# A change to a kernel

A Trainium2 kernel in raw Bass. Each change is traced through the code before it is run; then its result is given, and at the end why.

## The inputs

From the reference program:

~~~python
D_MODEL = 1024
BATCH = 1
SEQ = 512
DEPTH = 1
DEC_BATCH = 8
DEC_SEQ = 4
PAST_LEN = 4096
PAGE_SIZE = 128
MLA_HEADS = 8
QK_NOPE_DIM = 64
QK_ROPE_DIM = 32
V_HEAD_DIM = 64
Q_LORA_RANK = 384
KV_LORA_RANK = 256
KV_CACHE_DIM = KV_LORA_RANK + QK_ROPE_DIM
ROPE_THETA = 10000.0
MLA_SCALE = (QK_NOPE_DIM + QK_ROPE_DIM) ** -0.5
Q_BLOCK = 128
LRU_WIDTH = D_MODEL // 2
LRU_BLOCKS = 8
LRU_BLOCK_DIM = LRU_WIDTH // LRU_BLOCKS
LRU_C = 8.0
CONV_WIDTH = 4
MIX_OUT = MLA_HEADS * V_HEAD_DIM + LRU_WIDTH
IN_PROJ_DIM = Q_LORA_RANK + KV_LORA_RANK + QK_ROPE_DIM + 2 * LRU_WIDTH
IN_SPLITS = (Q_LORA_RANK, Q_LORA_RANK + KV_LORA_RANK, Q_LORA_RANK + KV_LORA_RANK + QK_ROPE_DIM,
             Q_LORA_RANK + KV_LORA_RANK + QK_ROPE_DIM + LRU_WIDTH)
N_MEM = 256
MEM_HEADS = 4
MEM_HEAD_DIM = D_MODEL // MEM_HEADS
D_FF = 4 * D_MODEL
EPS = 1e-6
F32 = jnp.float32
kernel_name = "hybrid_mla_rglru_memory_decode_step"
~~~

The reference program's inputs, by name, type and shape:

~~~text
x_prompt: float32 [1, 512, 1024]
x_sample: float32 [8, 4, 1024]
cache_mla: float32 [1, 320, 128, 288]
cache_mem_k: float32 [1, 8, 256, 4, 256]
cache_mem_v: float32 [1, 8, 256, 4, 256]
state_lru_h: float32 [1, 8, 512]
state_conv: float32 [1, 8, 3, 512]
page_table: int32 [8, 32]
mem_prompt: float32 [1, 256, 1024]
norm_mix_g: float32 [1, 1024]
w_in: float32 [1, 1024, 1696]
q_norm_g: float32 [1, 384]
w_q_up: float32 [1, 384, 768]
kv_norm_g: float32 [1, 256]
w_uk: float32 [1, 256, 8, 64]
w_uv: float32 [1, 256, 8, 64]
conv_w: float32 [1, 4, 512]
conv_b: float32 [1, 512]
lru_w_a: float32 [1, 8, 64, 64]
lru_b_a: float32 [1, 512]
lru_w_x: float32 [1, 8, 64, 64]
lru_b_x: float32 [1, 512]
lru_lambda: float32 [1, 512]
w_out: float32 [1, 1024, 1024]
norm_mem_g: float32 [1, 1024]
mem_norm_g: float32 [1, 1024]
w_mem_q: float32 [1, 1024, 1024]
w_mem_k: float32 [1, 1024, 1024]
w_mem_v: float32 [1, 1024, 1024]
w_mem_o: float32 [1, 1024, 1024]
norm_mlp_g: float32 [1, 1024]
w_up: float32 [1, 1024, 4096]
w_down: float32 [1, 4096, 1024]
final_norm_g: float32 [1024]
~~~

## The kernel

This version passes the check below. Parts that the changes do not touch are left out, as marked.

~~~python
import concourse.bass as bass
from concourse import mybir
from contextlib import ExitStack
F32 = mybir.dt.float32
F32R = mybir.dt.float32r
I32 = mybir.dt.int32
U32 = mybir.dt.uint32
ALU = mybir.AluOpType
ACT = mybir.ActivationFunctionType
AX = mybir.AxisListType.X
D, TP, BD, TD = 1024, 512, 8, 4
TS = BD * TD
T = TP + TS
HALF = T // 2
KD = D // 128
PAGES, PAGE, POOL = 32, 128, 320
H, DN, DR, DV = 8, 64, 32, 64
# ... lines 18 to 28 left out
A_N = 4 * H
# ... lines 30 to 41 left out
T_IN, T_MK, T_MV, T_QU, T_UV, T_UK = 0, 14, 22, 30, 36, 40
# ... lines 43 to 50 left out
ORDER = (2, 3, 1, 0)
# ... lines 52 to 59 left out
def build(nc, x_prompt, x_sample, cache_mla, cache_mem_k, cache_mem_v, state_lru_h, state_conv, page_table,
# ... lines 61 to 67 left out
    with ctx:
        def sem(name):
            return ctx.enter_context(nc.semaphore(name))
        base = (nc.sbuf_base + 63) // 64 * 64
        top = [base]
        def at(name, shape, dt, offset):
            return nc.alloc_sbuf_tensor_at(name, shape, dt, offset=offset)
# ... lines 75 to 82 left out
        ident = keep("ident", [128, 128])
# ... lines 84 to 98 left out
        act_hi = keep("act_hi", [128, KD, T], F32R)
        act_lo = keep("act_lo", [128, KD, T], F32R)
        W0 = top[0]
# ... lines 102 to 135 left out
        vecrow = at("vecrow", [128, 128], F32, Q0)
# ... lines 137 to 141 left out
        R0 = Q0 + 17408
# ... lines 143 to 155 left out
        Kb = at("Kb", [128, 4, TP], F32, M0)
        vn = at("vn", [128, 4, 512], F32, M0 + 8192)
# ... lines 158 to 163 stand in the diff
        qln = at("qln", [128, 2, CR], F32, P0 + 28672)
        pn = at("pn", [128, 2, 32], F32, R0 + 3456)
# ... lines 166 to 174 left out
        ps = [at("ps0", [128, 512], F32, M0 + 50112), at("ps1", [128, 512], F32, R0)]
# ... lines 176 to 206 left out
        gps = ctx.enter_context(nc.psum_tensor("gps", [128, 4, 512], F32))
        aux = ctx.enter_context(nc.psum_tensor("aux", [128, 4, 512], F32))
        ident_in, const_in, vec_in, side_in = sem("ident_in"), sem("const_in"), sem("vec_in"), sem("side_in")
        x_in = [sem(f"x_in{i}") for i in range(5)]
        mem_in = sem("mem_in")
        raw_in = [sem(f"raw_in{i}") for i in range(2)]
        raw_rest = [sem(f"raw_rest{i}") for i in range(2)]
        w_ready, pool_step, w_half, w_hi = sem("w_ready"), sem("pool_step"), sem("w_half"), sem("w_hi")
        tile_done = sem("tile_done")
# ... lines 216 to 240 stand in the diff
        idx_ok = sem("idx_ok")
        new_pe, new_dve, new_act = sem("new_pe"), sem("new_dve"), sem("new_act")
# ... lines 243 to 249 stand in the diff
                                     "hi", "lo"))
        res_ok = sem("res_ok")
        mlp_r, mlp_sq, mlp_hi, mlp_lo = sem("mlp_relu"), sem("mlp_sq"), sem("mlp_hi"), sem("mlp_lo")
        y_T, y_a, y_d, y_out = sem("y_T"), sem("y_a"), sem("y_d"), sem("y_out")
# ... lines 254 to 278 left out
        def _(sp):
# ... lines 280 to 355 left out
            sp.wait_ge(at_lo, 4)
# ... lines 357 to 368 left out
            for i in range(2, 8):
                load_unit(U_OUT + i, wout_v[:, :, 128 * i:128 * i + 128], 1024)
# ... lines 371 to 377 stand in the diff
                if i == 4:
# ... lines 379 to 403 left out
        def _(pool):
# ... lines 405 to 407 left out
            def split(slot, n, k, first_raw, used):
# ... lines 409 to 414 left out
                nc.gpsimd.tensor_tensor(wlo[:, slot, 0:n], wraw[:, slot, 0:n], whi[:, slot, 0:n].bitcast(F32),
                                        ALU.subtract).then_inc(w_ready, 1)
            def split_first():
                pool.wait_ge(raw_in[0], 16)
                for z in range(2):
# ... lines 420 to 423 left out
                    nc.gpsimd.tensor_tensor(wlo[:, 0, part], wraw[:, 0, part], whi[:, 0, part].bitcast(F32),
                                            ALU.subtract).then_inc((w_half, w_ready)[z], 1)
            def split_rest(u):
                slot = u % 2
                pool.wait_ge(raw_in[slot], 16 * (u // 2 + 1))
                for z in range(2):
                    part = slice(512 * z, 512 * z + 512)
                    pool.wait_ge(w_hi, 2 * (u - U_MK) + z + 1)
                    ins = nc.gpsimd.tensor_tensor(wlo[:, slot, part], wraw[:, slot, part],
                                                  whi[:, slot, part].bitcast(F32), ALU.subtract)
                    ins.then_inc((w_half, w_ready)[z], 1)
            def gather(n):
# ... lines 436 to 458 stand in the diff
                if U_MK <= u < U_QU:
# ... lines 460 to 464 left out
                if u == 2:
                    pool.wait_ge(ident_in, 32)
                    pool.wait_ge(nx_var, 3)
                    for i in range(5):
                        w = 128 if i < 4 else TS
                        nc.gpsimd.tensor_scalar(dg[0:w, i, 0:w], ident[0:w, 0:w], rsx[0:w, i:i + 1], 1.0, ALU.mult,
# ... lines 471 to 477 stand in the diff
            def free_tile(t):
                if t >= 2:
                    pe.wait_ge(tile_free[t % 2], t // 2)
# ... lines 481 to 507 left out
            def gates(w):
                if w == 0:
                    pe.wait_ge(side_in, 64)
                    pe.wait_ge(mn_lo, KD)
# ... lines 512 to 526 left out
            def head_turn():
                pe.wait_ge(vec_in, 16 * 13)
                nc.tensor.transpose(aux[:, 0, 0:NVEC], vecrow[0:NVEC, :], ident[0:NVEC, 0:NVEC])
# ... lines 530 to 539 stand in the diff
                for z in range(2):
                    if i >= 2:
                        pe.wait_ge((xt_a, xt_d)[z], i - 1)
                    for k in range(4):
                        mm = nc.tensor.transpose(aux[:, 2 * (i % 2) + z, 128 * k:128 * k + n],
                                                 xs[0:n, i, (4 * z + k) * 128:(4 * z + k + 1) * 128],
                                                 ident[0:n, 0:n])
# ... lines 547 to 560 left out
            for i in range(14):
# ... lines 562 to 564 left out
                if i == 1:
                    pe.wait_ge(vec_ok, 2)
                    pe.wait_ge(nx_var, 4)
                    pe.wait_ge(mn_d, 3)
                    for m in range(2):
                        for k in range(KD):
# ... lines 571 to 577 stand in the diff
                    pe.wait_ge(lg_e, 4 * NW)
                    norm_sum(0, sq_qc[:, 0, :], (0, 1))
                    norm_sum(1, sq_qc[:, 2, :], (2, 3))
            def key_rope_swap():
                pe.wait_ge(const_in, 16 * 22)
                pe.wait_ge(nm_var, 2)
                pe.wait_ge(tile_free[0], 4)
# ... lines 585 to 591 stand in the diff
                free_tile(t)
# ... lines 593 to 602 left out
            def value_tile(n):
                u, p = U_MK + n, (n - 8) // 2
                pe.wait_ge(w_half, n + 2)
                if n % 2 == 0:
                    pe.wait_ge(tile_free[p % 2], T_MV // 2 + 2 * (p // 2))
# ... lines 608 to 620 left out
            def mem_turn(n):
                pe.wait_ge(tile_free[n % 2], (T_MK + n) // 2 + 1)
# ... lines 623 to 625 left out
                for m in range(2):
                    mm = nc.tensor.transpose(aux[:, 3, 128 * m:128 * m + 128], src[:, 128 * m:128 * m + 128],
                                             ident[:, :])
# ... lines 629 to 634 left out
                    mem_turn(n - 1)
# ... lines 636 to 642 stand in the diff
                    pe.wait_ge(q_rope, 2 * a - 1)
# ... lines 644 to 649 left out
            def row_turn(i):
# ... lines 651 to 658 left out
                nc.tensor.transpose(aux[0:n, 3, CR:ROW], kr[64:96, 128 * i:128 * i + n],
                                    ident[64:96, 64:96]).then_inc(row_T, 1)
            pe.wait_ge(nm_lo, 5)
            pe.wait_ge(kr_ok, 1)
# ... lines 663 to 681 left out
            def k_pair(j):
                t = T_UK + j
# ... lines 684 to 687 left out
                        lambda x, k, part: (cn_hi, cn_lo)[x][:, k, 0:TP], (None,)).then_inc(tile_done, 1)
# ... lines 689 to 694 stand in the diff
                for i in range(4):
                    h, c = 2 * g + i // 2, i % 2
                    o = 512 * c + 64 * h
                    mm = nc.tensor.transpose(gps[0:64, (1, 3, 2, 3)[g], 128 * i:128 * i + 128],
                                             wraw[:, U_UK % 2, o:o + 64], ident[:, :])
                mm.then_inc(wk_T, 1)
            def absorb():
                pe.wait_ge(wk_ev, 4)
                pe.wait_ge(tile_free[1], (T_UK + 3) // 2 + 1)
# ... lines 704 to 708 left out
            def absorb_back():
                pe.wait_ge(ql_ok, 1)
                for c in range(2):
                    for g in range(2):
                        o = 256 * c + 128 * g
                        mm = nc.tensor.transpose(W_BANK[:, o:o + 128], qln[:, g, 128 * c:128 * c + 128], ident[:, :])
                mm.then_inc(ql_ps, 1)
            def new_rows():
                pe.wait_ge(ql_ok, 2)
                for g in range(2):
                    out = W_BANK[:, 32 * g:32 * g + 32]
                    for c in range(2):
                        nc.tensor.matmul(out, qlat[:, c, 4 * g:4 * g + 4, :].rearrange("p b q -> p (b q)"),
# ... lines 722 to 727 stand in the diff
            pe.wait_ge(q_ok, 16 * H)
# ... lines 729 to 731 left out
            pe.wait_ge(tail_ev, 1)
            for n in range(4 * H + 5):
                if n < 4 * H:
                    h, i = 2 * (n // 8) + n % 2, ORDER[n % 8 // 2]
                    if n == 3:
                        absorb_turn(2)
                        absorb_turn(3)
# ... lines 739 to 744 stand in the diff
                        pe.wait_ge(k_ok, 2 * (n // 8) + n % 8 + 1)
                    if n >= 3:
                        pe.wait_ge(at_exp, n - 2)
                    nc.tensor.matmul(aux[:, n % 3, 0:128 * (i + 1)], q[0:96, h, 128 * i:128 * i + 128],
                                     Kb[0:96, h % 4, 0:128 * (i + 1)], start=True, stop=True).then_inc(at_s, 1)
                if n == 28:
# ... lines 751 to 757 stand in the diff
                        pe.wait_ge(wk_ev, 1)
                    for kt in range(ORDER[m % 8 // 2] + 1):
                        mm = nc.tensor.transpose(T_BANK[m % 2][:, 128 * kt:128 * kt + 128],
                                                 pb[m % 4][:, 128 * kt:128 * kt + 128], ident[:, :])
                    mm.then_inc(at_T, 1)
                m = n - 5
                if m >= 0 and m % 2:
                    j, i = m // 8, ORDER[m % 8 // 2]
                    pe.wait_ge(at_pT, m + 1)
                    if m == 1:
                        pe.wait_ge(wk_ev, 4)
# ... lines 769 to 775 stand in the diff
                            mm = nc.tensor.matmul(O_BANK[j % 2][64 * e:64 * e + 64, 128 * i:128 * i + 128],
# ... lines 777 to 782 stand in the diff
                    absorb_back()
            def turn(n):
                pe.wait_ge(page_in[n % 4], 16 * (n // 4) + 16)
                for i in range(8):
                    k = 8 * n + i
# ... lines 788 to 794 stand in the diff
                                                 pg[n % 4][:, 4 * j + z, 128 * c:128 * c + 128], ident[:, :])
# ... lines 796 to 888 left out
            pe.wait_ge(fold_dve, 3)
            for g in range(2):
# ... lines 891 to 896 left out
                mm.then_inc(fold_pe, 1)
            for g in range(2):
                out_part(0, 0, (g + 2,))
                pe.wait_ge(fold_dve, g + 4)
                for c in range(2):
                    mm = nc.tensor.transpose(aux[:, 0, 256 * c + 128 * g:256 * c + 128 * g + 128],
                                             fin[:, g, 128 * c:128 * c + 128], ident[:, :])
            mm.then_inc(fold_pe, 1)
# ... lines 905 to 907 left out
            pe.wait_ge(fold_dve, 6)
            for h in range(H):
                for c in range(2):
                    r = 64 * (h % 2)
# ... lines 912 to 920 stand in the diff
            for i in range(2, 8):
# ... lines 922 to 927 left out
            def key_turn(n):
# ... lines 929 to 933 left out
                elif n % 2 == 0:
                    pe.wait_ge(tile_free[n // 2], T_MO // 2)
# ... lines 936 to 961 left out
            for n in range(4 * MH + 3):
                if n < 4 * MH:
                    h, i = divmod(n, 4)
                    if n >= 2:
                        pe.wait_ge(at_exp, A_N + n - 1)
# ... lines 967 to 976 left out
                if n == 4 * MH:
                    pe.wait_ge(at_exp, A_N + n - 1)
# ... lines 979 to 988 left out
                m = n - 2
# ... lines 990 to 996 stand in the diff
                        mm = nc.tensor.transpose(aux[:, 2 + m % 2, 128 * mt:128 * mt + 128],
                                                 mp[:, m % 2, 128 * mt:128 * mt + 128], ident[:, :])
                    mm.then_inc(at_T, 1)
                if n == 4 * MH + 2:
                    pe.wait_ge(ks_o, 1)
                    pe.wait_ge(at_exp, A_N + 4 * MH)
                    for dd in range(2):
                        mm = nc.tensor.transpose(aux[:, 1, 128 * dd:128 * dd + 128], sctx[:, 128 * dd:128 * dd + 128],
                                                 ident[:, :])
                    mm.then_inc(ks_pT, 1)
                m = n - 3
                if m >= 0 and m % 4 == 3:
                    h = m // 4
                    pe.wait_ge(at_pT, A_N + m + 1)
                    for dd in range(2):
                        o = 2 * h + dd
                        if o >= 4:
                            pe.wait_ge(at_lo, 4 + o - 3)
# ... lines 1015 to 1017 left out
                        mm.then_inc(at_pv, 1)
# ... lines 1019 to 1066 left out
        def _(act):
            count = [0]
            def step(ins):
                count[0] += 1
                ins.then_inc(act_step, 1)
                act.wait_ge(act_step, count[0])
# ... lines 1073 to 1116 left out
            def norm_square(n, src, t):
                act.wait_ge(tile_free[t % 2], t // 2 + 1)
# ... lines 1119 to 1122 left out
            def norm_hi(j, t_of, hi_of, kt):
                for k in range(kt):
                    act.wait_ge(nm_t, NORM_BASE[j] + k + 1)
                    nc.scalar.copy(hi_of(k), t_of(k)).then_inc(nm_hi, 1)
            act.wait_ge(mem_in, 32)
            for m in range(2):
                nc.scalar.activation(mjunk[:, :], xs[:, m, :], ACT.Square, accum_out=nba[:, m:m + 1]).then_inc(mn_a, 1)
                act.wait_ge(mn_a, m + 1)
            act.wait_ge(mn_d, 1)
            nc.scalar.activation(nba[:, 4:6], nba[:, 2:4], ACT.Sqrt).then_inc(mn_a, 1)
            act.wait_ge(mn_a, 3)
            for m in range(2):
                nc.scalar.activation(xs[:, m, :], xs[:, m, :], ACT.Copy, scale=nba[:, 4 + m:5 + m]).then_inc(mn_d, 1)
            act.wait_ge(vec_ok, 2)
            o = VEC["lru_lambda"][0]
# ... lines 1138 to 1144 stand in the diff
            def weight_hi(n, z):
                u = U_MK + n
# ... lines 1147 to 1155 left out
                nc.scalar.copy(whi[:, u % 2, part], wraw[:, u % 2, part]).then_inc(w_hi, 1)
            def mem_copy(n):
                t = T_MK + n
                act.wait_ge(tile_done, t + 1)
                nc.scalar.copy(memKT[:, n, :], gps[:, 2 * (t % 2), 0:M]).then_inc(tile_free[t % 2], 1)
            def value_copy(p):
# ... lines 1162 to 1164 left out
                nc.scalar.copy(memV[:, :, 256 * p:256 * p + 256], gps[:, 2 * (p % 2):2 * (p % 2) + 2, 0:256]
                               ).then_inc(tile_free[p % 2], 2)
                if p == 3:
                    act.wait_ge(tile_free[0], T_QU // 2)
# ... lines 1169 to 1231 left out
            for n in range(1, 17):
# ... lines 1233 to 1245 left out
                if n in (4, 5, 6):
                    if n == 4:
                        act.wait_ge(lg_v, NW)
                        act.wait_ge(tile_free[0], T_MK // 2)
                        act.wait_ge(tile_free[1], T_MK // 2)
                    gelu_square(n - 4)
                if n == 8:
                    act.wait_ge(kr_ok, 1)
                    gelu_square(3)
                if n in (10, 11):
                    gelu_tanh(2 * n - 20)
                    gelu_tanh(2 * n - 19)
# ... lines 1258 to 1264 stand in the diff
                n = 128 if i < 4 else TS
                act.wait_ge(row_T, i + 1)
# ... lines 1267 to 1269 left out
                elif i in (2, 3):
                    act.wait_ge(row_out[i % 2], 16)
                dst = rowp[:, i % 2, :] if i < 4 else rows_s[:, :]
                nc.scalar.copy(dst, aux[0:n, 3, 0:ROW]).then_inc(row_ev, 1)
                act.wait_ge(row_ev, i + 1)
                if i < 4:
                    act.dma_start(rows_prompt[0, 0, 128 * i:128 * i + 128, :], dst).then_inc(row_out[i % 2], 16)
                else:
                    act.dma_start(rows_sample[0].rearrange("b t n -> (b t) n"), dst).then_inc(row_out[0], 16)
            for i in range(6):
# ... lines 1280 to 1289 left out
                act.sem_inc(tile_free[t % 2], 1)
# ... lines 1291 to 1294 left out
            act.wait_ge(q_ok, 16 * H)
            for i in range(4):
# ... lines 1297 to 1299 left out
                act.sem_inc(tile_free[t % 2], 1)
                act.sem_inc(v_ok, 1)
            def k_copy(j):
                t = T_UK + j
# ... lines 1304 to 1306 left out
                nc.scalar.copy(Kb[0:64, (2 * j) % 4, :], gps[0:64, 2 * (t % 2), :]).then_inc(k_ok, 1)
                nc.scalar.copy(Kb[0:64, (2 * j + 1) % 4, :], gps[64:128, 2 * (t % 2), :]).then_inc(k_ok, 1)
                act.wait_ge(k_ok, 2 * j + 2)
                act.sem_inc(tile_free[t % 2], 1)
# ... lines 1311 to 1317 stand in the diff
                    w = 128 * (ORDER[n % 8 // 2] + 1)
                    act.wait_ge(at_nm, n + 1)
                    if n >= 4:
                        act.wait_ge(at_T, n - 3)
                    nc.scalar.activation(pb[n % 4][:, 0:w], aux[:, n % 3, 0:w], ACT.Exp, bias=sm[:, 0, n:n + 1],
                                         scale=1.0, accum_out=sm[:, 1, n:n + 1]).then_inc(at_exp, 1)
                m = n - 3
                if 0 <= m < 4 * H:
                    j, i = m // 8, ORDER[m % 8 // 2]
                    act.wait_ge(at_T, m + 1)
                    if j:
                        act.wait_ge(at_pv, 4 * (j - 1) + m % 8 // 2 + 1)
# ... lines 1330 to 1340 stand in the diff
                        nc.scalar.activation(pn[:, g, :], gps[:, 2, 32 * g:32 * g + 32], ACT.Exp, bias=nmn[:, g:g + 1],
                                             scale=1.0, accum_out=sn[:, 1, g:g + 1]).then_inc(new_act, 1)
            def turned(n):
                for k in range(8 * n, 8 * n + 8, 2):
                    act.wait_ge(g_T, k + 1)
                    i = k % 8
                    nc.scalar.copy(cT[:, i // 4, 512 * (i % 4):512 * (i % 4) + 512], gps[:, (k + 1) % 4, :]).then_inc(g_ta, 1)
# ... lines 1348 to 1356 stand in the diff
                    act.wait_ge(g_PT, n - 1)
                nc.scalar.activation(ps[n % 2][:, :], aux[:, 1 + n % 2, :], ACT.Exp, bias=nm[:, n:n + 1],
# ... lines 1359 to 1361 left out
                if n < NH - 1:
                    turned(n + 1)
# ... lines 1364 to 1372 stand in the diff
                    raw_hi(h2_hi[:, k, :], k, gain)
                    square_of(j, k)
# ... lines 1375 to 1377 left out
            nc.scalar.activation(sst[:, 2:3], ident[:, 0:1], ACT.Exp)
# ... lines 1379 to 1387 left out
            for n in range(4 * MH + 3):
                if n < 4 * MH:
                    act.wait_ge(at_nm, A_N + n + 1)
                    if n >= 2:
                        act.wait_ge(at_T, A_N + n - 1)
                    nc.scalar.activation(mp[:, n % 2, :], aux[:, n % 2, 0:M], ACT.Exp, bias=msm[:, 0, n:n + 1],
                                         scale=MEM_SCALE, accum_out=msm[:, 1, n:n + 1]).then_inc(at_exp, 1)
# ... lines 1395 to 1443 left out
            act.wait_ge(row_out[0], 48)
            act.wait_ge(row_out[1], 32)
        @block.vector
        def _(dve):
            count = [0]
            loop = [0]
            def step(ins):
                count[0] += 1
                ins.then_inc(dve_step, 1)
                dve.wait_ge(dve_step, loop[0] + count[0])
            V = nc.vector
            V.memset(rsx[:, :], 1.0).then_inc(nx_var, 1)
# ... lines 1456 to 1462 stand in the diff
                              aux[:, 2 * (i % 2) + 1, :].rearrange("p (k n) -> p k n", k=4)[:, :, 0:n]
                              ).then_inc(xt_d, 1)
            dve.wait_ge(xt_d, 5)
            dve.wait_ge(vec_ok, 1)
            def raw_lo(lo, hi, k, gain, n):
                dve.wait_ge(nx_hi, n)
                V.scalar_tensor_tensor(out=lo, in0=XT[:, k, :], scalar=cols(gain, k), in1=hi.bitcast(F32),
                                       op0=ALU.mult, op1=ALU.subtract).then_inc(nx_lo, 1)
# ... lines 1471 to 1474 left out
            def norm_inverse(j, rs):
                V.reciprocal(rs, rs).then_inc(nm_var, 1)
            for k in range(KD):
                raw_lo(act_lo[:, k, :], act_hi[:, k, :], k, "norm_mix_g", k + 1)
# ... lines 1479 to 1481 left out
                if k == 6:
# ... lines 1483 to 1489 stand in the diff
            dve.wait_ge(mn_a, 2)
            step(V.tensor_scalar(nba[:, 2:4], nba[:, 0:2], 1.0 / D, EPS, ALU.mult, ALU.add))
            V.reciprocal(nba[:, 2:4], nba[:, 2:4]).then_inc(mn_d, 1)
            dve.wait_ge(mn_d, 1)
# ... lines 1494 to 1497 left out
            dve.wait_ge(mn_d, 3)
# ... lines 1499 to 1505 left out
            def scaled(t, dst):
                dve.wait_ge(tile_done, t + 1)
                V.tensor_tensor(halves(dst), gps[:, 2 * (t % 2):2 * (t % 2) + 2, 0:HALF], halves(rs0[:, :]), ALU.mult
                                ).then_inc(tile_free[t % 2], 1)
            def lru_in(w):
# ... lines 1511 to 1515 left out
                V.tensor_tensor(lxs[:, w, :, 3:7], steps(gps[:, p + 1, TP - HALF:HALF]), steps(rs0[:, TP:T]), ALU.mult
                                ).then_inc(tile_free[t % 2], 1)
            def conv(w):
                n = TP + 56
# ... lines 1520 to 1526 stand in the diff
                                                op0=ALU.mult, op1=ALU.add))
# ... lines 1528 to 1533 left out
            def sigmoid(w):
                dve.wait_ge(lg_e, 4 * w + 4)
                step(V.tensor_scalar(ge[w][:, 0, :], ge[w][:, 0, :], 1.0, None, ALU.add))
                V.reciprocal(ge[w][:, 0, :], ge[w][:, 0, :]).then_inc(lg_r, 1)
# ... lines 1538 to 1608 left out
            def norm_lo(j, t_of, hi_of, lo_of, kt):
                for k in range(kt):
                    dve.wait_ge(nm_hi, NORM_BASE[j] + k + 1)
                    V.tensor_tensor(lo_of(k), t_of(k), hi_of(k).bitcast(F32), ALU.subtract).then_inc(nm_lo, 1)
            R = slice(64, 96)
# ... lines 1614 to 1620 stand in the diff
            norm_lo(1, lambda k: qraw[:, k, :], lambda k: qn_hi[:, k, :], lambda k: qn_lo[:, k, :], 3)
            dve.wait_ge(kr_ok, 1)
# ... lines 1623 to 1633 left out
            V.tensor_copy(tail[:, :, 16:48].rearrange("p w (b t) -> p w b t", t=TD), lxs[:, :, :, 3:7]
                          ).then_inc(tail_ok, 1)
            dve.wait_ge(tail_ok, 1)
# ... lines 1637 to 1649 left out
            for w in range(NW):
                dve.wait_ge(gl_hi, w + 1)
                V.tensor_tensor(act_lo[:, 4 + w, :], lt[:, w, :], act_hi[:, 4 + w, :].bitcast(F32), ALU.subtract
                                ).then_inc(gl_lo, 1)
            for a in range(2):
# ... lines 1655 to 1657 left out
                dve.wait_ge(q_rope, 2 * a + 1)
# ... lines 1659 to 1665 stand in the diff
                if n == 18:
                    dve.wait_ge(tile_done, T_UK + 4)
# ... lines 1668 to 1671 left out
                elif n in (19, 21):
                    if n == 19:
                        dve.wait_ge(q_ok, 16 * H)
# ... lines 1675 to 1704 left out
            for n in range(4 * H + 8):
                if n < 4 * H:
                    w = 128 * (ORDER[n % 8 // 2] + 1)
                    dve.wait_ge(at_s, n + 1)
# ... lines 1709 to 1732 stand in the diff
                    i = k % 8
# ... lines 1734 to 1737 left out
            dve.wait_ge(at_pv, 2 * H)
# ... lines 1739 to 1756 left out
            dve.wait_ge(fold_pe, 1)
# ... lines 1758 to 1762 left out
            V.tensor_tensor(wt[:, :, :], ml[:, 0, :, :], mx[:, :].unsqueeze(1).to_broadcast([32, 9, BD]), ALU.subtract
                            ).then_inc(fold_dve, 1)
            dve.wait_ge(fold_act, 1)
# ... lines 1766 to 1768 left out
            V.tensor_tensor(wt[:, :, :], wt[:, :, :], mx[:, :].unsqueeze(1).to_broadcast([32, 9, BD]), ALU.mult
                            ).then_inc(fold_dve, 1)
            dve.wait_ge(fold_pe, 2)
            step(V.tensor_copy(wq[:, :], aux[:, 3, 0:18]))
            V.tensor_tensor(wd[:, :, :], pick[:, :].unsqueeze(1).to_broadcast([128, 16, 32]),
                            wq[:, 0:16].unsqueeze(2).to_broadcast([128, 16, 32]), ALU.mult).then_inc(fold_dve, 1)
            for g in range(2):
                dve.wait_ge(fold_pe, g + 3)
                V.scalar_tensor_tensor(out=fin[:, g, :], in0=ctxn[:, 256 * g:256 * g + 256], scalar=wq[:, 16 + g:17 + g],
# ... lines 1778 to 1786 stand in the diff
                step(V.tensor_tensor(x, gps[:, 2 * (t % 2):2 * (t % 2) + 2, 0:HALF], x, ALU.add))
                dve.sem_inc(tile_free[t % 2], 1)
# ... lines 1789 to 1794 left out
            def raw_norm(j, t0, gain):
# ... lines 1796 to 1802 left out
                V.reciprocal(rsn[:, :], rsn[:, :]).then_inc(nx_var, 1)
# ... lines 1804 to 1895 left out
def tables():
    import numpy as np
    f = np.float32
    pos = np.concatenate([np.arange(TP), np.tile(PAGES * PAGE + np.arange(TD), BD)]).astype(f)
    inv = (f(10000.0) ** (-np.arange(0, DR, 2).astype(f) / f(DR))).astype(f)
# ... lines 1901 to 1929 left out
~~~

## The check

Each version is built for the chip and then run in the instruction-level simulator with its race detector on. The run must end, and the outputs must be finite and agree with the reference within bounds. A version can fail by a data race, a semaphore race, a deadlock, NaN or inf, wrong values, a read of memory that it has not written, or a refusal by the build. The simulator fills memory that was never written with NaN and refuses most reads of bytes that still belong to an earlier tile. The race detector takes semaphore waits and drains, with what follows from them, as order. Queue order serves between TensorE's matmuls and transposes, except in the row-tile case below; on another engine it does not order a compute instruction's write after an earlier compute instruction's read, whatever the distance. It also counts as data races, when nothing orders them, two engines on one PSUM bank and 32-partition quadrant, reads included; two matmuls from different row tiles of one tiling mode into one bank and quadrant; and two Pool instructions in which different Q7 cores both read or both write the same 16 partitions, the cores being counted from each operand's start partition. A wait on an engine's compute instruction covers its earlier compute instructions. Most reads of SBUF or PSUM bytes last written under another tensor's name are refused, padding included.

## Change 1, to the kernel above

~~~diff
--- before.py
+++ after.py
@@ -158,6 +158,9 @@
         pb = [at(f"pb{i}", [128, 512], F32, o) for i, o in enumerate((M0 + 16384, M0 + 18432, COS0, COS0 + 2048))]
         pT = at("pT", [128, 2, 4, 512], F32, M0 + 20480)
         sm = at("sm", [128, 3, 32], F32, M0 + 36864)
+        rinv = at("rinv", [128, 512], F32, W0 + 18432)
+        rbx = at("rbx", [128, 4, 128], F32, R0)
+        osc = at("osc", [128, 512], F32, R0)
         cT = at("cT", [128, 2, 2048], F32, M0 + 18432)
         ropT = at("ropT", [128, 16, 32], F32, M0 + 34816)
         wukT = at("wukT", [64, H, CR], F32, P0 + 18432)
@@ -216,25 +219,26 @@
         tile_free = [sem("tile_free0"), sem("tile_free1")]
         dve_step, act_step = sem("dve_step"), sem("act_step")
         pool_set = sem("pool_set")
-        vec_T, vec_ok = sem("vec_T"), sem("vec_ok")
+        side_T, vec_ok = sem("side_T"), sem("vec_ok")
         xt_T, xt_a, xt_d = sem("xt_T"), sem("xt_a"), sem("xt_d")
         nm_sqa, nm_sum, nm_used, nm_var, nm_rs, nm_t, nm_hi, nm_lo = (
             sem(f"nm_{s}") for s in ("sqa", "sum", "used", "var", "rs", "t", "hi", "lo"))
         nx_hi, nx_lo, nx_sq, nx_acc, nx_ps, nx_var, nx_rt = (
             sem(f"nx_{s}") for s in ("hi", "lo", "sq", "acc", "ps", "var", "rt"))
-        mn_a, mn_d, mn_T, mn_hi, mn_lo = (sem(f"mn_{s}") for s in ("a", "d", "T", "hi", "lo"))
-        kr_swap, kr_ok = sem("kr_swap"), sem("kr_ok")
+        mn_a, mn_d, mn_hi, mn_lo = (sem(f"mn_{s}") for s in ("a", "d", "hi", "lo"))
+        kr_ok = sem("kr_ok")
         mem_half, mem_T, mem_ev, mem_out = sem("mem_half"), sem("mem_T"), sem("mem_ev"), [sem("mem_out0"), sem("mem_out1")]
         xc_ok, lg_ps, lg_e, lg_r, lg_a, lg_v, lg_s, lg_u = (
             sem(f"lru_{s}") for s in ("conv", "gates", "exp", "sig", "a", "v", "sqrt", "u"))
         gl_sq, gl_z, gl_e, gl_t, gl_hi, gl_lo = (sem(f"gelu_{s}") for s in ("sq", "z", "e", "t", "hi", "lo"))
-        tail_ok, tail_T, tail_ev = sem("tail_ok"), sem("tail_T"), sem("tail_ev")
+        tail_ok, tail_ev = sem("tail_ok"), sem("tail_ev")
         sp_a, sp_d = sem("softplus_act"), sem("softplus_dve")
         q_raw, q_swap, q_rope, q_ok = sem("q_raw"), sem("q_swap"), sem("q_rope"), sem("q_ok")
         row_T, row_ev, row_out = sem("row_T"), sem("row_ev"), [sem("row_out0"), sem("row_out1")]
         v_ok, k_rope, k_ok = sem("v_ok"), sem("k_rope"), sem("k_ok")
         at_s, at_nm, at_exp, at_p, at_T, at_pT, at_pv, at_hi, at_lo = (
             sem(f"at_{s}") for s in ("s", "nm", "exp", "p", "T", "pT", "pv", "hi", "lo"))
+        sum_inv, sum_wide, sum_ps, sum_sb, o_sc = (sem(f"sum_{s}") for s in ("inv", "wide", "ps", "sb", "o"))
         wk_T, wk_ev, ql_ps, ql_ok = sem("wk_T"), sem("wk_ev"), sem("ql_ps"), sem("ql_ok")
         page_in = [sem(f"page_in{r}") for r in range(4)]
         g_rope = sem("g_rope")
@@ -243,7 +247,6 @@
         g_T, g_ta, g_td, g_S, g_max, g_exp, g_PT, g_pe, g_V, g_cb = (
             sem(f"g_{s}") for s in ("T", "ta", "td", "S", "max", "exp", "PT", "pe", "V", "cb"))
         fold_pe, fold_dve, fold_act = sem("fold_pe"), sem("fold_dve"), sem("fold_act")
-        so_ps, so_hi, so_lo = sem("so_ps"), sem("so_hi"), sem("so_lo")
         kv_in = [sem(f"kv_in{i}") for i in range(8)]
         ks_zero, ks_q, ks_T, ks_ea, ks_ed, ks_S, ks_max, ks_exp, ks_p, ks_pT, ks_z, ks_pv, ks_o, ks_hi, ks_lo = (
             sem(f"ks_{s}") for s in ("zero", "q", "T", "ea", "ed", "S", "max", "exp", "p", "pT", "z", "pv", "o",
@@ -371,7 +374,7 @@
                 if i == 2:
                     load_kv(0)
                     load_kv(1)
-                    sp.wait_ge(so_ps, 1)
+                    sp.wait_ge(fold_pe, 6)
                     sp.wait_ge(row_out[0], 48)
                 if i < 4:
                     load_kv(i)
@@ -436,23 +439,43 @@
                 nc.gpsimd.indirect_dma_start(
                     pg[n % 4][:, :, :].rearrange("p k d -> p (k d)"), None, rows_of_pages,
                     bass.IndirectOffsetOnAxis(ap=idx[:, n:n + 1], axis=0)).then_inc(page_in[n % 4], 16)
+            def widen(j):
+                pool.wait_ge(sum_inv, j + 1)
+                nc.gpsimd.tensor_scalar(rbx[:, :, :].rearrange("p i (e d) -> p (i e) d", e=2),
+                                        sm[:, 1, 8 * j:8 * j + 8].unsqueeze(2).to_broadcast([128, 8, 64]), 1.0, 1.0,
+                                        ALU.mult, ALU.mult).then_inc(sum_wide, 1)
+            def out_lo(j):
+                pool.wait_ge(at_hi, j + 1)
+                nc.gpsimd.tensor_tensor(act_lo[:, j, 0:TP], osc[:, :], act_hi[:, j, 0:TP].bitcast(F32), ALU.subtract
+                                        ).then_inc(at_lo, 1)
+                pool.wait_ge(at_lo, j + 1)
             for u in range(U_MLP + len(MLP)):
                 n = 384 if U_QU <= u < U_UV else 1024
                 if u == U_OUT:
                     pool.wait_ge(idx_ok, 1)
                     pool.wait_ge(nm_lo, 5)
                     pool.wait_ge(gl_lo, NW)
-                    pool.wait_ge(tail_T, 1)
+                    pool.wait_ge(side_T, 5)
                     pool.wait_ge(tile_done, T_QU)
                     gather(0)
                     pool.wait_ge(tile_done, T_OUT)
                     nc.gpsimd.memset(qropez[:, :, :], 0.0).then_inc(pool_set, 1)
                     pool.wait_ge(wk_T, 4)
                     gather(1)
+                    pool.wait_ge(row_out[0], 48)
+                    pool.wait_ge(row_out[1], 32)
+                    widen(0)
+                    out_lo(0)
+                    widen(1)
                     pool.wait_ge(ql_ps, 2)
                     gather(2)
-                    pool.wait_ge(at_lo, 4)
+                    out_lo(1)
+                    widen(2)
+                    out_lo(2)
+                    widen(3)
+                    pool.wait_ge(o_sc, 4)
                     gather(3)
+                    out_lo(3)
                     for i in range(NH - 4):
                         pool.wait_ge(g_V, i + 1)
                         gather(i + 4)
@@ -471,7 +494,7 @@
                                                 ALU.mult).then_inc(pool_set, 1)
                 split(u % 2, n, u + 2 - (16 if u >= U_QU else 0), raw_count(u), last_tile(u - 2) + 1 if u >= 2 else None)
                 if u == U_OUT + 3:
-                    pool.wait_ge(so_ps, 1)
+                    pool.wait_ge(fold_pe, 6)
                     nc.gpsimd.memset(zq[:, :, :], 0.0).then_inc(ks_zero, 1)
         @block.tensor
         def _(pe):
@@ -530,10 +553,10 @@
                 for w in range(NW):
                     mm = nc.tensor.transpose(aux[:, 1, 32 * w:32 * w + 32], strow[0:32, 128 * w:128 * w + 128],
                                              ident[0:32, 0:32])
-                mm.then_inc(vec_T, 1)
+                mm.then_inc(side_T, 1)
             pe.wait_ge(ident_in, 32)
             pe.wait_ge(pool_set, 1)
-            nc.tensor.transpose(gps[:, 2, 0:8], vecrow[0:8, :], ident[0:8, 0:8]).then_inc(vec_T, 1)
+            nc.tensor.transpose(gps[:, 2, 0:8], vecrow[0:8, :], ident[0:8, 0:8]).then_inc(side_T, 1)
             for i in range(5):
                 n = 128 if i < 4 else TS
                 pe.wait_ge(x_in[i], 16)
@@ -571,7 +594,7 @@
                             b4 = k // 2
                             mm = nc.tensor.transpose(aux[:, b4, (k % 2) * 256 + 128 * m:(k % 2) * 256 + 128 * m + 128],
                                                      xs[:, m, 128 * k:128 * k + 128], ident[:, :])
-                    mm.then_inc(mn_T, 1)
+                    mm.then_inc(side_T, 1)
                 if I_LX + 3 <= i < I_LX + 3 + NW:
                     gates(i - I_LX - 3)
                 if i == I_GATE + 1:
@@ -585,7 +608,7 @@
                 for a in range(2):
                     mm = nc.tensor.matmul(aux[64:96, a, 0:HALF], swap[64:96, :], kr[64:96, a * HALF:(a + 1) * HALF],
                                           start=True, stop=True)
-                mm.then_inc(kr_swap, 1)
+                mm.then_inc(side_T, 1)
             def mem_tile(n):
                 u, t = U_MK + n, T_MK + n
                 pe.wait_ge(w_half, n + 2)
@@ -636,7 +659,7 @@
             pe.wait_ge(tail_ok, 1)
             for w in range(NW):
                 mm = nc.tensor.transpose(aux[0:48, 2, 128 * w:128 * w + 128], tail[:, w, :], ident[:, :])
-            mm.then_inc(tail_T, 1)
+            mm.then_inc(side_T, 1)
             def q_swap_(a):
                 pe.wait_ge(q_raw, a + 1)
                 if a:
@@ -689,6 +712,7 @@
             T_BANK = (gps[:, 1, :], aux[:, 3, :])
             O_BANK = (gps[:, 3, :], gps[:, 0, :])
             W_BANK = gps[:, 2, :]
+            R_BANK = (gps[:, 2, :], gps[:, 3, :], gps[:, 0, :], gps[:, 3, :])
             def absorb_turn(g):
                 if g >= 2:
                     pe.wait_ge(wk_ev, 2)
@@ -722,6 +746,17 @@
                                          cn[:, c, TP:T], start=(c == 0), stop=False)
                     mm = nc.tensor.matmul(out, qrc[0:96, 128 * g:128 * g + 128], kr[0:96, TP:T], start=False, stop=True)
                 mm.then_inc(new_pe, 1)
+            def sum_rows(j):
+                pe.wait_ge(sum_wide, j + 1)
+                if j == 0:
+                    pe.wait_ge(tile_free[1], (T_UK + 1) // 2 + 1)
+                else:
+                    pe.wait_ge(o_sc, j)
+                for pos in range(4):
+                    i = ORDER[pos]
+                    mm = nc.tensor.matmul(R_BANK[j][:, 128 * i:128 * i + 128], rbx[:, pos, :], ident[:, :],
+                                          start=True, stop=True)
+                mm.then_inc(sum_ps, 1)
             k_pair(0)
             absorb_turn(0)
             absorb_turn(1)
@@ -739,6 +774,8 @@
                     if n == 4:
                         pe.wait_ge(wk_ev, 3)
                         k_pair(1)
+                    if n == 15:
+                        pe.wait_ge(sum_sb, 1)
                     if n in (11, 15):
                         k_pair((n + 1) // 5)
                     if n % 8 < 2:
@@ -751,7 +788,7 @@
                     new_rows()
                 m = n - 3
                 if 0 <= m < 4 * H:
-                    pe.wait_ge(at_p, m + 1)
+                    pe.wait_ge(at_exp, m + 1)
                     if m >= 2:
                         pe.wait_ge(at_pT, m - 1)
                     elif m == 0:
@@ -769,7 +806,7 @@
                     if m == 9:
                         pe.wait_ge(tile_free[0], (T_UK + 2) // 2 + 1)
                     if m % 8 == 1 and m >= 16:
-                        pe.wait_ge(at_lo, j - 1)
+                        pe.wait_ge(sum_sb, j)
                     for kt in range(i + 1):
                         for e in range(2):
                             h = 2 * j + e
@@ -777,6 +814,8 @@
                                                   vn[:, kt, 64 * h:64 * h + 64], pT[:, e, kt, 128 * i:128 * i + 128],
                                                   start=(kt == 0), stop=(kt == i), skip_group_check=True)
                     mm.then_inc(at_pv, 1)
+                if n % 8 == 3 and n >= 11:
+                    sum_rows((n - 11) // 8)
                 if n == 18:
                     absorb()
                 if n == 22:
@@ -788,7 +827,7 @@
                     if k >= 4:
                         pe.wait_ge((g_ta, g_td)[k % 2], (k - 4) // 2 + 1)
                     else:
-                        pe.wait_ge((at_pT, new_act, at_lo, at_lo)[k], (4 * H, 2, 3, 4)[k])
+                        pe.wait_ge((at_pT, new_act, sum_sb, o_sc)[k], (4 * H, 2, 4, 4)[k])
                     for z in range(4):
                         c, j = divmod(i, 4)
                         mm = nc.tensor.transpose(gps[:, (k + 1) % 4, 128 * z:128 * z + 128],
@@ -912,9 +951,9 @@
                     mm = nc.tensor.matmul(aux[r:r + 64, 3, TS * (h // 2):TS * (h // 2) + TS],
                                           wuv[:, c, 64 * h:64 * h + 64], ctxa[:, c, :, TD * h:TD * h + TD],
                                           start=(c == 0), stop=(c == 1))
-            mm.then_inc(so_ps, 1)
+            mm.then_inc(fold_pe, 1)
             out_part(1, 1, (4, 5, 6, 7))
-            pe.wait_ge(so_lo, 1)
+            pe.wait_ge(fold_dve, 7)
             out_part(0, 1, (0, 1, 2, 3)).then_inc(tile_done, 1)
             out_part(1, 0, (0, 1, 2, 3))
             out_part(1, 1, (0, 1, 2, 3)).then_inc(tile_done, 1)
@@ -990,7 +1029,7 @@
                 if 0 <= m < 4 * MH:
                     if m == 0:
                         pe.wait_ge(ks_z, 1)
-                    pe.wait_ge(at_p, A_N + m + 1)
+                    pe.wait_ge(at_p, m + 1)
                     if m >= 2:
                         pe.wait_ge(at_pT, A_N + m - 1)
                     for mt in range(2):
@@ -1138,7 +1177,7 @@
             nc.scalar.activation(spl[:, 0, :], vec[:, o:o + NW], ACT.Exp, scale=-1.0).then_inc(sp_a, 1)
             act.wait_ge(sp_d, 1)
             nc.scalar.activation(spl[:, 1, :], spl[:, 0, :], ACT.Ln).then_inc(sp_a, 1)
-            act.wait_ge(mn_T, 1)
+            act.wait_ge(side_T, 3)
             for k in range(KD):
                 nc.scalar.activation(mT_hi[:, k, :], aux[:, k // 2, (k % 2) * 256:(k % 2) * 256 + 256], ACT.Copy,
                                      scale=cols("mem_norm_g", k)).then_inc(mn_hi, 1)
@@ -1258,7 +1297,7 @@
                 if n in (15, 16):
                     gelu_hi(2 * n - 30)
                     gelu_hi(2 * n - 29)
-            act.wait_ge(tail_T, 1)
+            act.wait_ge(side_T, 5)
             act.wait_ge(gl_lo, NW)
             nc.scalar.copy(tnat[:, :], aux[0:48, 2, :]).then_inc(tail_ev, 1)
             def row_copy(i):
@@ -1311,7 +1350,7 @@
             T_BANK = (gps[:, 1, :], aux[:, 3, :])
             act.wait_ge(k_rope, 4)
             k_copy(0)
-            for n in range(4 * H + 7):
+            for n in range(4 * H + 10):
                 if n < 4 * H:
                     if n in (6, 11, 16):
                         k_copy(n // 5)
@@ -1330,11 +1369,16 @@
                     nc.scalar.copy(pT[:, m % 2, 0:i + 1, 128 * i:128 * i + 128],
                                    T_BANK[m % 2][:, 0:128 * (i + 1)].rearrange("p (k n) -> p k n", n=128)
                                    ).then_inc(at_pT, 1)
-                m = n - 7
-                if m >= 0 and m % 8 == 7:
-                    j = m // 8
-                    act.wait_ge(at_pv, 4 * j + 4)
-                    nc.scalar.copy(act_hi[:, j, 0:TP], gps[:, 3 - 3 * (j % 2), :]).then_inc(at_hi, 1)
+                if n % 8 == 4 and n >= 12:
+                    j = (n - 12) // 8
+                    act.wait_ge(sum_ps, j + 1)
+                    if j:
+                        act.wait_ge(o_sc, j)
+                    nc.scalar.copy(rinv[:, :], gps[:, (2, 3, 0, 3)[j], :]).then_inc(sum_sb, 1)
+                if n % 8 == 1 and n >= 17:
+                    j = (n - 17) // 8
+                    act.wait_ge(o_sc, j + 1)
+                    nc.scalar.copy(act_hi[:, j, 0:TP], osc[:, :]).then_inc(at_hi, 1)
                 if n == 31:
                     act.wait_ge(new_dve, 1)
                     for g in range(2):
@@ -1348,9 +1392,11 @@
             def keep_ctx(n):
                 act.wait_ge(g_V, n + 1)
                 nc.scalar.copy(ctxh[:, n, :], aux[:, 3, 0:256]).then_inc(g_cb, 1)
+            act.wait_ge(at_pv, 2 * H)
             turned(0)
             act.wait_ge(row_out[0], 48)
             act.wait_ge(row_out[1], 32)
+            act.wait_ge(at_lo, 4)
             for n in range(NH):
                 act.wait_ge(g_max, n + 1)
                 if n >= 2:
@@ -1364,9 +1410,9 @@
             act.wait_ge(fold_dve, 1)
             nc.scalar.activation(wt[:, :, :], wt[:, :, :], ACT.Exp).then_inc(fold_act, 1)
             keep_ctx(NH - 1)
-            act.wait_ge(so_ps, 1)
+            act.wait_ge(fold_pe, 6)
             nc.scalar.copy(act_hi[:, 0:4, TP:T], aux[:, 3, 0:4 * TS].rearrange("p (k n) -> p k n", k=4)
-                           ).then_inc(so_hi, 1)
+                           ).then_inc(fold_act, 1)
             def raw_norm(j, gain):
                 for k in range(KD):
                     act.wait_ge(res_ok, 8 * (j - 1) + k + 1)
@@ -1456,7 +1502,7 @@
             for i in range(5):
                 n = 128 if i < 4 else TS
                 if i == 0:
-                    dve.wait_ge(vec_T, 1)
+                    dve.wait_ge(side_T, 1)
                     V.tensor_copy(vec[:, 0:8], gps[:, 2, 0:8]).then_inc(vec_ok, 1)
                 dve.wait_ge(xt_T, 2 * i + 2)
                 V.tensor_copy(XT[:, 4:8, 128 * i:128 * i + n],
@@ -1483,7 +1529,7 @@
                     dve.wait_ge(nx_rt, 1)
                     V.reciprocal(rsx[:, 0:5], rsx[:, 0:5]).then_inc(nx_var, 1)
             dve.wait_ge(nx_var, 3)
-            dve.wait_ge(vec_T, 2)
+            dve.wait_ge(side_T, 2)
             V.tensor_copy(vec[:, 8:NVEC], aux[:, 0, 8:NVEC])
             V.tensor_copy(st[:, :, :], aux[:, 1, 0:128].rearrange("p (w n) -> p w n", w=NW)).then_inc(vec_ok, 1)
             dve.wait_ge(vec_ok, 2)
@@ -1520,7 +1566,7 @@
                 cw = lambda j: vec[:, VEC["conv_w"][0] + NW * j + w:VEC["conv_w"][0] + NW * j + w + 1]
                 dve.wait_ge(tile_free[(I_LX + w) % 2], (I_LX + w) // 2 + 1)
                 if w == 0:
-                    dve.wait_ge(mn_T, 1)
+                    dve.wait_ge(side_T, 3)
                 step(V.tensor_scalar(cvt[:, 0:n], lxa[:, w, 0:n], cw(0), cols("conv_b", w), ALU.mult, ALU.add))
                 for j in (1, 2):
                     step(V.scalar_tensor_tensor(out=cvt[:, 0:n], in0=lxa[:, w, j:j + n], scalar=cw(j), in1=cvt[:, 0:n],
@@ -1614,7 +1660,7 @@
             norm_scale(0, lambda k: cn[:, k, :], "kv_norm_g", rstd_qc[:, :], 2)
             norm_scale(1, lambda k: qraw[:, k, :], "q_norm_g", rstd_q[:, :], 3)
             norm_lo(0, lambda k: cn[:, k, :], lambda k: cn_hi[:, k, :], lambda k: cn_lo[:, k, :], 2)
-            dve.wait_ge(kr_swap, 1)
+            dve.wait_ge(side_T, 4)
             step(V.tensor_tensor(halves(lt[R, 3, :]), aux[R, 0:2, 0:HALF], halves(sinT[R, :]), ALU.mult))
             step(V.tensor_tensor(kr[R, :], kr[R, :], cosT[R, :], ALU.mult))
             V.tensor_tensor(kr[R, :], kr[R, :], lt[R, 3, :], ALU.add).then_inc(kr_ok, 1)
@@ -1659,7 +1705,7 @@
                 V.tensor_tensor(qr[:, a, :], qr[:, a, :], ntq[:, :], ALU.add).then_inc(q_rope, 1)
                 dve.wait_ge(q_rope, 2 * a + 2)
             dve.wait_ge(gl_lo, NW)
-            dve.wait_ge(tail_T, 1)
+            dve.wait_ge(side_T, 5)
             for s in range(4):
                 V.tensor_copy(Kb[R, s, :], kr[R, 0:TP]).then_inc(k_rope, 1)
             def absorbed(n):
@@ -1709,24 +1755,20 @@
                     dg = aux[:, n % 3, w - 128:w]
                     step(V.tensor_tensor(dg, dg, causal[:, :], ALU.add))
                     V.tensor_reduce(sm[:, 0, n:n + 1], aux[:, n % 3, 0:w], AX, ALU.max, negate=True).then_inc(at_nm, 1)
-                m = n - 1
-                if 0 <= m < 4 * H:
-                    w = 128 * (ORDER[m % 8 // 2] + 1)
-                    dve.wait_ge(at_exp, m + 1)
-                    step(V.reciprocal(sm[:, 1, m:m + 1], sm[:, 1, m:m + 1]))
-                    V.tensor_scalar(pb[m % 4][:, 0:w], pb[m % 4][:, 0:w], sm[:, 1, m:m + 1], None, ALU.mult
-                                    ).then_inc(at_p, 1)
+                if n % 8 == 1 and n >= 9:
+                    j = (n - 9) // 8
+                    dve.wait_ge(at_exp, 8 * j + 8)
+                    V.reciprocal(sm[:, 1, 8 * j:8 * j + 8], sm[:, 1, 8 * j:8 * j + 8]).then_inc(sum_inv, 1)
                 if n == 2:
                     turned_uk(2)
                     turned_uk(3)
                 if 18 <= n <= 33:
                     absorbed(n)
-                m = n - 8
-                if m >= 0 and m % 8 == 7:
-                    j = m // 8
-                    dve.wait_ge(at_hi, j + 1)
-                    V.tensor_tensor(act_lo[:, j, 0:TP], gps[:, 3 - 3 * (j % 2), :], act_hi[:, j, 0:TP].bitcast(F32),
-                                    ALU.subtract).then_inc(at_lo, 1)
+                if n % 8 == 7 and n >= 15:
+                    j = (n - 15) // 8
+                    dve.wait_ge(at_pv, 4 * j + 4)
+                    dve.wait_ge(sum_sb, j + 1)
+                    V.tensor_tensor(osc[:, :], gps[:, 3 - 3 * (j % 2), :], rinv[:, :], ALU.mult).then_inc(o_sc, 1)
             def turned(n):
                 for k in range(8 * n + 1, 8 * n + 8, 2):
                     dve.wait_ge(g_T, k + 1)
@@ -1778,9 +1820,9 @@
                                        in1=aux[:, 2 - g, 0:256], op0=ALU.mult, op1=ALU.add).then_inc(fold_dve, 1)
             dve.wait_ge(fold_pe, 5)
             V.tensor_copy(ctxa[:, :, :, :].rearrange("p c b q -> p (c b q)"), aux[:, 0, :]).then_inc(fold_dve, 1)
-            dve.wait_ge(so_hi, 1)
+            dve.wait_ge(fold_act, 2)
             V.tensor_tensor(act_lo[:, 0:4, TP:T], aux[:, 3, 0:4 * TS].rearrange("p (k n) -> p k n", k=4),
-                            act_hi[:, 0:4, TP:T].bitcast(F32), ALU.subtract).then_inc(so_lo, 1)
+                            act_hi[:, 0:4, TP:T].bitcast(F32), ALU.subtract).then_inc(fold_dve, 1)
             def residual(t, k):
                 dve.wait_ge(tile_done, t + 1)
                 x = halves(XT[:, k, :])
~~~

### Trace

1. Diff inventory, in order.
- Buffers: new `rinv` at W0+18432, `rbx` and `osc` both at R0, 2048 bytes per partition each.
- Semaphores: `vec_T`, `mn_T`, `kr_swap` and `tail_T` merge into `side_T`; `so_ps`, `so_hi` and `so_lo` merge into `fold_pe`, `fold_act` and `fold_dve`. New: `sum_inv, sum_wide, sum_ps, sum_sb, o_sc`.
- SP: `so_ps` becomes `fold_pe` 6.
- Pool: new `widen(j)` and `out_lo(j)`, placed among the gathers at `u == U_OUT`; `zq` memset waits `fold_pe` 6.
- PE: `side_T` increments; `R_BANK`; `sum_rows(j)` at n = 11, 19, 27, 35; `sum_sb` 1 before `k_pair(3)`; transposes of `pb` wait `at_exp` instead of `at_p`; PV reuse waits `sum_sb`; page turns wait `sum_sb` and `o_sc`; memory attention waits `at_p` m+1.
- ACT: loop to 4H+10; copies R bank to `rinv`, and `osc` to `act_hi`; extra waits before page attention.
- DVE: per-row normalisation removed; one reciprocal of 8 columns per head pair; `osc` = O bank times `rinv`.

2. Merged `side_T`. The PE increments it in program order: `vecrow` transpose 1, `head_turn` 2, memory transposes at i = 1 give 3, key swap 4, tail 5. The waits are 1, 2, 3, 4 and 5 in the matching places. Every increment sits on a PE matmul or transpose, and the tensor engine page of the Trainium skill states that MATMULs complete in program order, so value k means the first k are done. This closes.

3. Merged fold semaphores. DVE increments of `fold_dve`: `wt` 1, `wt` 2, `wd` 3, `fin` 4 and 5, `ctxa` 6, `act_lo` 7. The PE waits 6 before the `wuv` matmuls and 7 before `out_part(0, 1, ...)`. `fold_pe` is 5 for the `ctxa` transposes (the DVE waits 5), then 6 for the sample outputs. `fold_act` goes 1 then 2, both on ACT. The counts agree. `at_p` now belongs only to memory attention, and its wait drops `A_N`, which agrees with the removal of the 32 earlier increments.

4. Shape and value of the sums. Row n of pair j has column 8j + n%8, with head e = n%2 and pos = n%8//2. `widen` lays column 2·pos+e into `rbx[:, pos, 64e:64e+64]`. The matmul with `ident` gives out[64e+d, q] = 1/sum for query block `ORDER[pos]`, written at column 128i. The O bank keeps head e at rows 64e and block i at 128i, so the product is the right one. Unnormalised P through PV and a later division is the same mathematics. The widen is SBUF to SBUF, legal on Pool.

5. Bank reuse. O banks are 3, 0, 3, 0. R banks are 2, 3, 0, 3. R1 enters bank 3 after `o_sc` 1, when O0 has been read. R2 enters bank 0 after `o_sc` 2. R3 enters bank 3 after `o_sc` 3. PV for j = 2 (bank 3) waits `sum_sb` 2, and for j = 3 (bank 0) waits `sum_sb` 3. R0 in bank 2 comes after k_pair(1), through `tile_free[1]` 21, and k_pair(3) in bank 2 waits `sum_sb` 1. The banks are kept apart.

6. Does the new chain PE → Pool → PE make progress? The PE at n = 11 runs, in this order in the stream, `k_pair((11+1)//5)` = `k_pair(2)`, the score of row 11, the transposes of m = 8, and then `sum_rows(0)`, whose first line is `pe.wait_ge(sum_wide, 1)`. The PE stream stops there until Pool runs `widen(0)`.

`widen(0)` itself needs `sum_inv` 1, given by the DVE at n = 9 after `at_exp` 8. Rows 0 to 9 are scored well before n = 11, so this part is available.

7. What stands before `widen(0)` on Pool? At `u == U_OUT`: `idx_ok`, `nm_lo`, `gl_lo`, `side_T` 5, `tile_done` T_QU, `gather(0)`, then `pool.wait_ge(tile_done, T_OUT)`, the `qropez` memset, `wk_T` 4, `gather(1)`, both `row_out` waits, and only then `widen(0)`. `wk_T` 4 comes from the absorb turns issued by n = 3. The `row_out` waits are met by DMAs from ACT before its attention loop. `tile_done` T_OUT remains.

8. What is T_OUT? Its line is left out, but the printed uses bound it. Tiles are numbered on one line: T_UK is 40 and `k_pair(j)` is tile T_UK + j, each with `then_inc(tile_done, 1)`, j = 0..3, so tiles 40 to 43. The DVE waits `tile_done, T_UK + 4` for the finished K tiles. Output tiles come after these in the PE stream and are waited for as `tile_done` t+1, so the first has index 44. A T_OUT below 44 would make the numbering overlap k_pair tiles.

9. Value of `tile_done` when the PE stands at `sum_rows(0)`: tiles 0 to 39 before attention, `k_pair(0)` before the loop, `k_pair(1)` at n = 4, `k_pair(2)` at n = 11. That is 43. `k_pair(3)` comes at n = 15, since (15+1)//5 = 3. It lies behind `sum_rows(0)` on the same PE queue, and it also waits for `sum_sb` 1, itself a consequence of `sum_wide` 1.

So Pool waits for 44, the PE holds at 43 until `sum_wide` is 1, and `sum_wide` 1 stands behind Pool's wait. Could another engine raise `tile_done`? It counts finished matmul tiles on the PE; printed increments are all PE instructions. Queue order on Pool puts `widen(0)` behind its wait, so nothing breaks the circle. In the old version the attention loop needed nothing from behind this wait on Pool before n = 15, so the same wait was harmless.

10. Remaining places, briefly. `osc` and `rbx` share R0: the `rbx` matmul is followed by `sum_ps`, `sum_sb` and then the `osc` write; `widen(1)` follows `out_lo(0)`, which reads `osc` and, through `at_hi` 1, follows ACT's read of it. Pool rewrites after reads that semaphores order. `rinv` is rewritten only after `o_sc` j. These are sound but lie after the stall.

11. Weighing. The merged counters and the bank rotation hold. The circle Pool `tile_done` T_OUT → `k_pair(3)` → `sum_rows(0)` → `sum_wide` → Pool does not depend on timing and is met at n = 11. The forecast is a deadlock, with the unseen value of T_OUT as the only uncertainty.

Verdict before the run: it deadlocks (chance of passing: 4 in 100).

### Result

The version deadlocked.

~~~text
DeadlockException: Deadlock detected!
simulate(): machine quiescent with 14 timeline(s) still parked — deadlock:
  Core 0: PE waits for PL, PL waits for PE.
  Core 0: PE is stuck at I-2948 (EventSemaphore, just before kernel.py:757): sum_wide (Sem193) is 0 and must be >= 1. PL I-808 (TensorScalarPtr, kernel.py:444) would add 1, but comes 4 instructions after I-800, where PL is stuck; 3 more instructions would add to it.
  Core 0: PL is stuck at I-800 (Memset, kernel.py:462): tile_done (Sem118) is 43 and must be >= 44. PE I-2995 (Matmult, kernel.py:510) would add 1, but comes 3
~~~

## Trying a fix

Step 9 found this circle: PE at I-2948 needs `sum_wide` 1, PL at I-800 needs `tile_done` 44 and has 43. PL I-808 is `widen(0)`. It must precede the `T_OUT` wait, taking along the `row_out` waits that free R0. The message's last line is cut.

~~~diff
--- before.py
+++ after.py
@@ -459,11 +459,11 @@
                     pool.wait_ge(tile_done, T_QU)
                     gather(0)
+                    pool.wait_ge(row_out[0], 48)
+                    pool.wait_ge(row_out[1], 32)
+                    widen(0)
                     pool.wait_ge(tile_done, T_OUT)
                     nc.gpsimd.memset(qropez[:, :, :], 0.0).then_inc(pool_set, 1)
                     pool.wait_ge(wk_T, 4)
                     gather(1)
-                    pool.wait_ge(row_out[0], 48)
-                    pool.wait_ge(row_out[1], 32)
-                    widen(0)
                     out_lo(0)
                     widen(1)
~~~

`widen(0)` now needs only `sum_inv` 1 and the row stores, so `sum_rows(0)`, `sum_sb` 1 and `k_pair(3)` follow and bring `tile_done` to 44. Pool then reaches `out_lo(0)` and `widen(1)` before `sum_rows(1)` needs them; the later pairs also close by count. Risk remains in left-out placements: what else `rinv` and R0 overlap, and whether every row store precedes attention. A race hidden behind the deadlock is possible, yet a pass is more likely. Chance of passing: 76 in 100.

The patched version passed the check.

The run confirms that the circle is gone and that no second fault showed; the patched version was not run on a chip. The patch cures the fault and keeps the whole change. "needs only `sum_inv` 1 and the row stores" is too narrow: the waits from `idx_ok` to `tile_done` T_QU still stand ahead. That the `row_out` waits free R0 is a guess at left-out lines.

## Why change 1 failed

The rule, from code and message: a wait must not stand on a queue ahead of the instruction that its producer needs first.

The T_OUT wait also stands in the passing kernel. There the printed lines show nothing that the attention loop needs from Pool behind it before `k_pair(3)` at n = 15: `at_lo` came from the DVE, and the printed wait for the gathers stands in the page turns after the loop (the readers of `qropez` are left out).

A chip would hang too (not run): the Trainium skill's page on debugging hangs lists unsatisfiable semaphore waits as a cause.

The trace in hindsight. The forecast was right, by the real cause. Steps 6 to 9 decided it. Step 8 bounded T_OUT, whose definition is left out, by the numbering of tiles; the message settles that doubt. Step 7's claim that the `row_out` waits are met before ACT's attention loop rests partly on left-out calls of `row_copy`; the patched version, which has the same waits before `widen(0)`, bears out that they hold up nothing that the loop needs. The trace named no second fault, and the patched version showed none.

To carry over. When a change makes an in-order queue feed a loop that it did not feed before, list every wait standing ahead of the new producer on that queue and check that none needs work which the consumer issues only after its new wait.
